# A change to a kernel

A Trainium2 kernel in Tile. Each change is traced through the code before it is run; then its result is given, and at the end why.

## The inputs

From the reference program:

~~~python
D_MODEL = 2048
BATCH = 1
SEQ = 256
DEPTH = 2
N_A_LAYERS = DEPTH // 2
N_B_LAYERS = DEPTH - N_A_LAYERS
CHUNK = 128
A_WIDTH = D_MODEL
A_GROUPS = 8
A_GROUP_DIM = A_WIDTH // A_GROUPS
HEAD_DIM = 64
N_Q_HEADS = D_MODEL // HEAD_DIM
N_KV_HEADS = 4
Q_PER_KV = N_Q_HEADS // N_KV_HEADS
WINDOW = 128
ROPE_THETA = 10000.0
D_FF = 4 * D_MODEL
LN_EPS = 1e-5
DEEPNORM_ALPHA = (2.0 * DEPTH) ** 0.25
DEEPNORM_BETA = (8.0 * DEPTH) ** -0.25
kernel_name = "yoco_sgu_swa_sink_deepnorm_trunk"
_drawn_inputs = setup_inputs
def setup_inputs(seed: int = 0) -> dict:
    key = jax.random.key(seed)
    ks = jax.random.split(key, 20)
    f32 = jnp.float32
    def nrm(k, shape, scale):
        return jax.random.normal(k, shape, f32) * scale
    x = jax.random.normal(ks[0], (BATCH, SEQ, D_MODEL), f32)
    a_w_in = nrm(ks[1], (N_A_LAYERS, D_MODEL, 2 * A_WIDTH), D_MODEL ** -0.5)
    a_b_in = nrm(ks[2], (N_A_LAYERS, 2 * A_WIDTH), 0.02)
    a_ln_v_g = 1.0 + nrm(ks[3], (N_A_LAYERS, A_WIDTH), 0.02)
    a_ln_v_b = nrm(ks[4], (N_A_LAYERS, A_WIDTH), 0.02)
    a_w_s = nrm(ks[5], (N_A_LAYERS, A_GROUPS, CHUNK, CHUNK), CHUNK ** -0.5)
    a_b_s = 1.0 + nrm(ks[6], (N_A_LAYERS, A_GROUPS, CHUNK), 0.1)
    a_w_out = nrm(ks[7], (N_A_LAYERS, A_WIDTH, D_MODEL), DEEPNORM_BETA * A_WIDTH ** -0.5)
    w_k = nrm(ks[8], (D_MODEL, N_KV_HEADS * HEAD_DIM), D_MODEL ** -0.5)
    w_v = nrm(ks[9], (D_MODEL, N_KV_HEADS * HEAD_DIM), DEEPNORM_BETA * D_MODEL ** -0.5)
    kv_w = jnp.concatenate([w_k, w_v], axis=-1)
    kv_b = nrm(ks[10], (2 * N_KV_HEADS * HEAD_DIM,), 0.02)
    b_w_q = nrm(ks[11], (N_B_LAYERS, D_MODEL, N_Q_HEADS * HEAD_DIM), D_MODEL ** -0.5)
    b_b_q = nrm(ks[12], (N_B_LAYERS, N_Q_HEADS * HEAD_DIM), 0.02)
    b_sinks = nrm(ks[13], (N_B_LAYERS, N_Q_HEADS), 1.0)
    b_w_o = nrm(ks[14], (N_B_LAYERS, N_Q_HEADS * HEAD_DIM, D_MODEL),
                DEEPNORM_BETA * (N_Q_HEADS * HEAD_DIM) ** -0.5)
    mlp_w_up = nrm(ks[15], (DEPTH, D_MODEL, D_FF), DEEPNORM_BETA * D_MODEL ** -0.5)
    mlp_w_down = nrm(ks[16], (DEPTH, D_FF, D_MODEL), DEEPNORM_BETA * D_FF ** -0.5)
    ln_g = 1.0 + nrm(ks[17], (DEPTH, 2, D_MODEL), 0.02)
    ln_b = nrm(ks[18], (DEPTH, 2, D_MODEL), 0.02)
    return {"x": x, "a_w_in": a_w_in, "a_b_in": a_b_in, "a_ln_v_g": a_ln_v_g,
            "a_ln_v_b": a_ln_v_b, "a_w_s": a_w_s, "a_b_s": a_b_s, "a_w_out": a_w_out,
            "kv_w": kv_w, "kv_b": kv_b, "b_w_q": b_w_q, "b_b_q": b_b_q,
            "b_sinks": b_sinks, "b_w_o": b_w_o, "mlp_w_up": mlp_w_up,
            "mlp_w_down": mlp_w_down, "ln_g": ln_g, "ln_b": ln_b}
def setup_inputs(seed=0):
    import zlib
    import numpy as np
    out = dict(_drawn_inputs(seed))
    spreads = {}
    factors = {'a_b_in': 8.0,
     'a_ln_v_g': 31.234,
     'a_ln_v_b': 31.882,
     'kv_b': 7.821,
     'b_b_q': 64.0,
     'b_sinks': 8.0,
     'a_b_s': 3.63,
     'b_w_q': 2.919}
    for name, (base, spread) in spreads.items():
        noise = np.random.default_rng([zlib.crc32(name.encode()), seed]).standard_normal(out[name].shape)
        drawn = base * np.exp(spread * noise) if base else spread * noise
        out[name] = __import__('jax').numpy.asarray(drawn.astype(out[name].dtype))
    for name, factor in factors.items():
        out[name] = (out[name] * factor).astype(out[name].dtype)
    return out
~~~

## The kernel

This version passes the check below.

~~~python
from contextlib import ExitStack
from functools import partial
import numpy as np
import concourse.bass as bass
import concourse.tile as tile
from concourse import mybir
from concourse._compat import with_exitstack
from concourse.masks import make_identity
F32 = mybir.dt.float32
F32R = mybir.dt.float32r
AF = mybir.ActivationFunctionType
ALU = mybir.AluOpType
AX = mybir.AxisListType
P = 128
S = 256
NT = S // P
D = 2048
NK = D // P
DFF = 4 * D
NFC = DFF // D
HD = 64
NQH = D // HD
NKV = 4
QPK = NQH // NKV
NG = 8
ALPHA = 4.0 ** 0.25
EPS = 1e-5
NEG = -3.0e38
TILE = 1024
RAW = 4
SLOTS = 5
EXTRA_SLOTS = 5
TAIL_LEAD = 6
TAIL_TURNS = (11, 12, 13, 13)
HEAD_LEAD = 4
HEAD_TURNS = (2, 3, 4, 5)
class Weights:
    def __init__(self, tc, pool, tiles):
        self.tc, self.nc, self.pool, self.tiles = tc, tc.nc, pool, tiles
        self.others = []
        self.borrowed, self.borrowed_from = [], 0
        self.raw, self.parts, self.held = {}, {}, []
        self.n_raw = self.n_split = self.n_used = 0
        self.free = {"w": SLOTS, "extra": 0}
        self.extra, self.extra_end = None, 0
        self.in_order = False
    def lend(self, pool, end):
        self.extra, self.extra_end = pool, end
        self.free["extra"] = EXTRA_SLOTS
    def borrow(self, tile, first):
        self.borrowed, self.borrowed_from = [(tile[:, i, 0], tile[:, i, 1]) for i in range(4)], first
    def _place(self, n):
        if n >= self.borrowed_from and self.borrowed:
            return "borrowed", *self.borrowed.pop(0)
        for kind, pool, bufs in (("extra", self.extra, EXTRA_SLOTS), ("w", self.pool, SLOTS)):
            left = self.extra_end - n
            if self.free[kind] and (0 < left <= EXTRA_SLOTS or left > 2 * EXTRA_SLOTS
                                    if kind == "extra" else not 0 < left <= EXTRA_SLOTS):
                self.free[kind] -= 1
                return kind, *(pool.tile([P, TILE], F32R, tag=f"w_{part}", bufs=bufs, name=f"w_{part}")
                               for part in ("hi", "lo"))
        return None
    def ahead(self, n_split=None):
        nc = self.nc
        n_split = len(self.tiles) if n_split is None else n_split
        while self.n_split < min(n_split, len(self.tiles)):
            place = self._place(self.n_split)
            if place is None:
                break
            kind, hi, lo = place
            self.load(self.n_split + 1)
            raw = self.raw.pop(self.n_split)
            for s in self.pieces(self.n_split):
                nc.scalar.copy(out=hi[:, s], in_=raw[:, s])
                sub = nc.vector.tensor_tensor(out=lo[:, s], in0=raw[:, s], in1=hi[:, s].bitcast(F32),
                                              op=ALU.subtract)
                if self.in_order:
                    self.tc.keep_in_program_order(sub)
            self.parts[self.n_split] = (hi, lo, kind)
            self.n_split += 1
    def pieces(self, n):
        return [slice(0, TILE // 2), slice(TILE // 2, TILE)] if n == 0 else [slice(0, TILE)]
    def load(self, n):
        while self.n_raw < min(n, len(self.tiles)):
            raw = self.pool.tile([P, TILE], F32, tag="w_raw", bufs=RAW, name="w_raw")
            for s in self.pieces(self.n_raw):
                self.dma(raw[:, s], self.tiles[self.n_raw][:, s])
            self.raw[self.n_raw] = raw
            self.n_raw += 1
            if self.others:
                self.dma(*self.others.pop(0))
    def dma(self, out, in_):
        self.tc.keep_in_program_order(self.nc.sync.dma_start(out=out, in_=in_))
    def get(self, ahead=None):
        n = self.n_used
        self.n_used += 1
        self.ahead(None if ahead is None else n + 1 + ahead)
        self.load(self.n_split + RAW)
        hi, lo, kind = self.parts.pop(n)
        self.held.append(kind)
        return hi, lo
    def release(self):
        kind = self.held.pop(0)
        if kind != "borrowed":
            self.free[kind] += 1
@with_exitstack
def trunk(ctx: ExitStack, tc: tile.TileContext, t, out):
    nc = tc.nc
    const = ctx.enter_context(tc.tile_pool(name="const", bufs=1))
    wpool = ctx.enter_context(tc.tile_pool(name="wpool", bufs=1))
    big = ctx.enter_context(tc.tile_pool(name="big", bufs=1))
    bc = ctx.enter_context(tc.tile_pool(name="bc", bufs=2))
    work = ctx.enter_context(tc.tile_pool(name="work", bufs=2))
    small = ctx.enter_context(tc.tile_pool(name="small", bufs=2))
    psum = ctx.enter_context(tc.tile_pool(name="psum", bufs=2, space=bass.MemoryType.PSUM))
    def tiles_of(name):
        w = t[name]
        return [w[i] for i in range(w.shape[0])]
    order = []
    ends = {}
    for name in ("win_v", "win_u", "wout", "mlp0", "kv", "wq", "wo", "mlp1"):
        order += (mlp_order(tiles_of("up" + name[3:]), tiles_of("down" + name[3:]))
                  if name.startswith("mlp") else tiles_of(name))
        ends[name] = len(order)
    weights = Weights(tc, wpool, order)
    ident = const.tile([P, P], F32, name="ident")
    make_identity(nc, ident)
    half = const.tile([P, 1], F32, name="half")
    nc.gpsimd.memset(half, -0.5)
    warm = const.tile([P, 1], F32, name="warm")
    nc.scalar.activation(out=warm, in_=half, func=AF.Gelu)
    zeros = work.tile([P, 512], F32, tag="part", name="zeros")
    nc.vector.memset(zeros, 0.0)
    for n in range(2):
        ps = psum.tile([P, 512], F32, tag="aux", name="ps_w")
        nc.tensor.matmul(out=ps, lhsT=zeros[:, 0:P], rhs=zeros, start=True, stop=True)
    def load_wide(name):
        c = bc.tile([P, D], F32, tag="wide", name=f"b_{name}")
        for s in (slice(0, D // 2), slice(D // 2, D)):
            weights.others.append((c[:, s], t[name][:, s].partition_broadcast(P)))
        return c
    def split(dst_hi, dst_lo, src):
        nc.scalar.copy(out=dst_hi, in_=src)
        nc.vector.tensor_tensor(out=dst_lo, in0=src, in1=dst_hi.bitcast(F32), op=ALU.subtract)
    def row_steps(stat, apart=False):
        if apart:
            ps = [psum.tile([P, 512], F32, tag="mm", name="ps_r") for tok in range(NT)]
        else:
            both = psum.tile([P, NT, 512], F32, tag="mm", name="ps_r")
            ps = [both[:, tok, :] for tok in range(NT)]
        def step(i, tok, hi, lo):
            for j in range(2):
                k = 2 * i + j
                wh, wl = hi[:, j * 512:(j + 1) * 512], lo[:, j * 512:(j + 1) * 512]
                xh = stat[:, k, tok * P:(tok + 1) * P]
                xl = stat[:, k, S + tok * P:S + (tok + 1) * P]
                first, last = k == 0, k == NK - 1
                nc.tensor.matmul(out=ps[tok], lhsT=xh, rhs=wh, start=first, stop=False)
                nc.tensor.matmul(out=ps[tok], lhsT=xh, rhs=wl, start=False, stop=False)
                nc.tensor.matmul(out=ps[tok], lhsT=xl, rhs=wh, start=False, stop=last)
        return ps, [partial(step, i) for i in range(NK // 2)]
    def rows_product(stat, fillers=None):
        ps, steps = row_steps(stat)
        for i, step in enumerate(steps):
            hi, lo = weights.get()
            for tok in range(NT):
                step(tok, hi, lo)
            weights.release()
            if fillers is not None:
                fillers(i)
        return ps
    def col_steps(stat):
        ps = psum.tile([P, 2, 2 * S], F32, tag="mm", name="ps_c")
        def step(i, tok, hi, lo):
            s = slice(0, S) if tok is None else slice(tok * P, (tok + 1) * P)
            def both(a):
                return a if tok is None else a.rearrange("p (h t) -> p h t", h=2)[:, :, s]
            for j in range(4):
                k = 4 * i + j
                for b in range(2):
                    w = slice(j * 256 + b * P, j * 256 + (b + 1) * P)
                    first, last = k == 0, k == NK - 1
                    def high():
                        nc.tensor.matmul(out=both(ps[:, b, :]), lhsT=hi[:, w], rhs=both(stat[:, k, :]),
                                         start=first, stop=last)
                    def low():
                        nc.tensor.matmul(out=ps[:, b, s], lhsT=lo[:, w], rhs=stat[:, k, s],
                                         start=False, stop=False)
                    for half in ((low, high) if last else (high, low)):
                        half()
        return ps, [partial(step, i) for i in range(NK // 4)]
    def cols_product(stat, fillers=None):
        ps, steps = col_steps(stat)
        for i, step in enumerate(steps):
            hi, lo = weights.get()
            step(None, hi, lo)
            weights.release()
            if fillers is not None:
                fillers(i)
        return ps
    turns = []
    def skewed(steps, lead, done=None, turn_at=()):
        held = []
        for i in range(len(steps) + lead):
            if i < len(steps):
                held.append(weights.get(1 if turns else None))
                steps[i](0, *held[-1])
                if i == len(steps) - 1 and done is not None:
                    done(0)
            if i >= lead:
                steps[i - lead](1, *held.pop(0))
                weights.release()
            for _ in range(turn_at.count(i)):
                turns.pop(0)()
        if done is not None:
            done(1)
    def gather_halves(ps, bias=None):
        part = work.tile([P, 2, S], F32, tag="part", name="part")
        if bias is None:
            nc.scalar.copy(out=part, in_=ps[:, :, S:])
        else:
            for b in range(2):
                nc.scalar.activation(out=part[:, b, :], in_=ps[:, b, S:], func=AF.Identity,
                                     bias=bias[:, b:b + 1])
        full = work.tile([P, 2, S], F32, tag="full", name="full")
        nc.vector.tensor_tensor(out=full, in0=ps[:, :, 0:S], in1=part, op=ALU.add)
        return full
    def stats_tile():
        return small.tile([P, NT, 4, 6], F32, tag="stats", name="stats")
    def moments(stats, tok):
        mv = small.tile([P, 2], F32, tag="mv", bufs=4, name="mv")
        nc.vector.bn_aggr(out=mv, in_=stats[:, tok])
        ve = small.tile([P, 1], F32, tag="ve", bufs=4, name="ve")
        nc.vector.tensor_scalar(out=ve, in0=mv[:, 1:2], scalar1=EPS, scalar2=None, op0=ALU.add)
        rstd = small.tile([P, 1], F32, tag="rstd", bufs=4, name="rstd")
        nc.gpsimd.tensor_tensor(out=rstd, in0=ve, in1=half, op=ALU.pow)
        return mv[:, 0:1], rstd
    def norm_rows(acc, stats, g, b, tok, done):
        mu, rstd = moments(stats, tok)
        shift = small.tile([P, 1], F32, tag="shift", bufs=4, name="shift")
        nc.vector.scalar_tensor_tensor(out=shift, in0=mu, scalar=-1.0, in1=rstd,
                                       op0=ALU.mult, op1=ALU.mult)
        for q in (3, 0, 1, 2):
            s = slice(q * 512, (q + 1) * 512)
            a = acc[:, tok, s]
            if q == 3:
                nc.scalar.activation(out=a, in_=a, func=AF.Identity, scale=rstd, bias=shift)
                nc.gpsimd.tensor_tensor(out=a, in0=a, in1=g[:, s], op=ALU.mult)
                nc.gpsimd.tensor_tensor(out=a, in0=a, in1=b[:, s], op=ALU.add)
            else:
                nc.vector.scalar_tensor_tensor(out=a, in0=a, scalar=mu, in1=g[:, s],
                                               op0=ALU.subtract, op1=ALU.mult)
                nc.vector.scalar_tensor_tensor(out=a, in0=a, scalar=rstd, in1=b[:, s],
                                               op0=ALU.mult, op1=ALU.add)
                done(q)
        done(3)
    def norm_transposed(acc, stats, g, b, xT, tok):
        def turn(q):
            pt = psum.tile([P, 4, P], F32, tag="aux", name="pt")
            for k in range(4):
                kk = slice((4 * q + k) * P, (4 * q + k + 1) * P)
                nc.tensor.transpose(out=pt[:, k, :], in_=acc[:, tok, kk], identity=ident)
            kk = slice(4 * q, 4 * q + 4)
            split(xT[:, kk, tok * P:(tok + 1) * P], xT[:, kk, S + tok * P:S + (tok + 1) * P], pt)
        norm_rows(acc, stats, g, b, tok, lambda q: turns.append(partial(turn, q)))
    def residual(acc, ps, n, stats, scale, toks=range(NT)):
        s = slice(n * 512, (n + 1) * 512)
        for tok in toks:
            nc.vector.scalar_tensor_tensor(out=acc[:, tok, s], in0=acc[:, tok, s], scalar=scale,
                                           in1=ps[tok], op0=ALU.mult, op1=ALU.add)
            if stats is not None:
                nc.vector.bn_stats(out=stats[:, tok, n, :], in_=acc[:, tok, s])
    def last_rows(x, stat, stats, scale, norm, norm_turns=True):
        ps, steps = row_steps(stat, apart=True)
        def done(tok):
            weights.in_order = True
            residual(x, ps, 3, stats, scale, [tok])
            norm(tok)
        skewed(steps, TAIL_LEAD, done, TAIL_TURNS if norm_turns else ())
    def borrow(tag, first):
        if first < len(order):
            weights.borrow(big.tile([P, 4, 2, TILE], F32R, tag=tag, name="lent"), first)
    def mlp(x, xT, norm, loads, tags, end):
        stats = stats_tile()
        x_tag, h_tag = tags
        for fc in range(NFC):
            def act(c, ps):
                full = gather_halves(ps)
                nc.vector.scalar_tensor_tensor(out=full, in0=full, scalar=0.0, in1=full,
                                               op0=ALU.max, op1=ALU.mult)
                split(hT[:, 2 * c:2 * c + 2, 0:S], hT[:, 2 * c:2 * c + 2, S:], full)
            c0 = 0
            if fc == 1:
                loads()
            if fc == 0:
                c0 = HEAD_LEAD // 4
                heads = [col_steps(xT) for _ in range(c0)]
                skewed([f for _, steps in heads for f in steps], HEAD_LEAD, turn_at=HEAD_TURNS)
            hT = big.tile([P, NK, 2 * S], F32R, tag=h_tag, name="hT")
            if fc == 0:
                for c in range(c0):
                    act(c, heads[c][0])
            for c in range(c0, NK // 2):
                act(c, cols_product(xT))
                if c == 2:
                    weights.in_order = False
            if fc == NFC - 1:
                borrow(x_tag, end)
            for n in range(4):
                st = stats if fc == NFC - 1 else None
                scale = ALPHA if fc == 0 else 1.0
                if n == 3 and fc == NFC - 1:
                    last_rows(x, hT, st, scale, partial(norm, stats, hT), end < len(order))
                else:
                    residual(x, rows_product(hT), n, st, scale)
    cos = const.tile([P, S], F32, name="cos")
    sin = const.tile([P, S], F32, name="sin")
    bk = const.tile([P, 2], F32, name="bk")
    bq = const.tile([P, NK], F32, name="bq")
    bvv = const.tile([P, NKV * HD], F32, name="bvv")
    sink = const.tile([P, NQH], F32, name="sink")
    mask = const.tile([P, 2 * P], F32, name="mask")
    nc.gpsimd.memset(mask, 0.0)
    nc.gpsimd.affine_select(out=mask, in_=mask, compare_op=ALU.is_gt, fill=NEG, base=0,
                            pattern=[[1, 2 * P]], channel_multiplier=-1)
    nc.gpsimd.affine_select(out=mask, in_=mask, compare_op=ALU.is_ge, fill=NEG, base=P,
                            pattern=[[-1, 2 * P]], channel_multiplier=1)
    x = big.tile([P, NT, D], F32, tag="xa", name="x")
    xT = big.tile([P, NK, 2 * S], F32R, tag="A", name="xT")
    with tc.tile_pool(name="gating", bufs=1) as gp:
        raw = gp.tile([P, NK, S], F32, tag="uT", name="raw")
        for q in range(8):
            for k in ([slice(0, 1), slice(1, 2)] if q == 0 else [slice(2 * q, 2 * q + 2)]):
                weights.dma(raw[:, k, :], t["xT"][:, k, :])
                if k.start == 0:
                    weights.load(1)
                split(xT[:, k, 0:S], xT[:, k, S:], raw[:, k, :])
            weights.ahead(q + 1)
            weights.load(q + 2)
        bv = gp.tile([P, NK, S], F32, tag="uT", name="bv").rearrange("p k s -> p (k s)")
        for n in range(4):
            s = slice(n * 512, (n + 1) * 512)
            weights.others.append((bv[:, s], t["b_in_v"][:, s].partition_broadcast(P)))
        bs = gp.tile([P, NG * P], F32, name="bs")
        wsT = gp.tile([P, NG, P], F32, name="wsT")
        lnv_g = bc.tile([P, D], F32, tag="wide", name="lnv_g")
        lnv_b = bc.tile([P, D], F32, tag="wide", name="lnv_b")
        bu = gp.tile([P, NK], F32, name="bu")
        weights.others.append((wsT, t["w_sT"]))
        for w, name in ((lnv_g, "lnv_g"), (lnv_b, "lnv_b")):
            for s in (slice(0, D // 2), slice(D // 2, D)):
                weights.others.append((w[:, s], t[name][:, s].partition_broadcast(P)))
        weights.others.append((bu, t["b_in_u"]))
        weights.others.append((bs, t["b_s"].partition_broadcast(P)))
        for b in range(NT):
            for s in (slice(0, D // 2), slice(D // 2, D)):
                weights.others.append((x[:, b, s], t["x"][b * P:(b + 1) * P, s]))
        weights.others += [(cos, t["cos"]), (sin, t["sin"]), (bk, t["b_k"]), (bq, t["b_q"]),
                           (bvv, t["b_v"].partition_broadcast(P)),
                           (sink, t["sinks"].partition_broadcast(P))]
        v = gp.tile([P, NT, D], F32, name="v")
        vstats = stats_tile()
        for n in range(4):
            ps = rows_product(xT)
            if n == 1:
                nc.gpsimd.affine_select(out=wsT, in_=wsT, compare_op=ALU.is_ge, fill=0.0, base=0,
                                        pattern=[[0, NG], [1, P]], channel_multiplier=-1)
            s = slice(n * 512, (n + 1) * 512)
            for tok in range(NT):
                tmp = work.tile([P, 512], F32, tag="part", name="tmp")
                nc.vector.tensor_tensor(out=tmp, in0=ps[tok], in1=bv[:, s], op=ALU.add)
                nc.scalar.activation(out=v[:, tok, s], in_=tmp, func=AF.Gelu)
                nc.vector.bn_stats(out=vstats[:, tok, n, :], in_=v[:, tok, s])
        def norm_v():
            for tok in range(NT):
                mu, rstd = moments(vstats, tok)
                for q in range(4):
                    s = slice(q * 512, (q + 1) * 512)
                    nc.vector.scalar_tensor_tensor(out=v[:, tok, s], in0=v[:, tok, s], scalar=mu,
                                                   in1=lnv_g[:, s], op0=ALU.subtract, op1=ALU.mult)
                    nc.vector.scalar_tensor_tensor(out=v[:, tok, s], in0=v[:, tok, s], scalar=rstd,
                                                   in1=lnv_b[:, s], op0=ALU.mult, op1=ALU.add)
        uT = gp.tile([P, NK, S], F32, tag="uT", name="uT")
        yT = big.tile([P, NK, 2 * S], F32R, tag="B", name="yT")
        def gate(g):
            ps = psum.tile([P, 2, NT, P], F32, tag="aux", name="ps_g")
            for b in range(2):
                for c in range(NT):
                    d = (2 * g + b) * P
                    nc.tensor.matmul(out=ps[:, b, c, :], lhsT=v[:, c, d:d + P], rhs=wsT[:, g, :],
                                     start=True, stop=True)
            sg = work.tile([P, 2 * NT, P], F32, tag="part", name="sg")
            nc.vector.tensor_tensor(
                out=sg, in0=ps.rearrange("p b c i -> p (b c) i"),
                in1=bs[:, g * P:(g + 1) * P].unsqueeze(1).to_broadcast([P, 2 * NT, P]), op=ALU.add)
            y = work.tile([P, 2, S], F32, tag="full", name="y")
            nc.vector.tensor_tensor(out=y, in0=sg.rearrange("p (b c) i -> p b (c i)", b=2),
                                    in1=uT[:, 2 * g:2 * g + 2, :], op=ALU.mult)
            split(yT[:, 2 * g:2 * g + 2, 0:S], yT[:, 2 * g:2 * g + 2, S:], y)
        for c in range(NK // 2):
            ps = cols_product(xT)
            full = gather_halves(ps)
            for b in range(2):
                kk = 2 * c + b
                nc.scalar.activation(out=uT[:, kk, :], in_=full[:, b, :], func=AF.Gelu,
                                     bias=bu[:, kk:kk + 1])
            if c == 0:
                norm_v()
            if c >= 2:
                gate(c - 2)
        gate(6)
        gate(7)
    stats = stats_tile()
    g0, b0 = load_wide("ln_g00"), load_wide("ln_b00")
    with tc.tile_pool(name="extra0", bufs=1) as extra:
        weights.lend(extra, ends["mlp0"])
        borrow("A", ends["wout"])
        for n in range(3):
            residual(x, rows_product(yT), n, stats, ALPHA)
        last_rows(x, yT, stats, ALPHA, lambda tok: norm_transposed(x, stats, g0, b0, yT, tok))
        kept = []
        def norm(stats, hT, tok):
            kept[2:] = [hT]
            norm_transposed(x, stats, *kept, tok)
        mlp(x, yT, norm, lambda: kept.extend((load_wide("ln_g01"), load_wide("ln_b01"))),
            ("B", "A"), ends["mlp0"])
        xT = kept[2]
    with tc.tile_pool(name="attn", bufs=2) as attn:
        def rope(ps, bias, out_, scale):
            full = gather_halves(ps, bias)
            swap = attn.tile([P, 2, S], F32, tag="swap", name="swap")
            for q in range(4):
                src, dst = slice((q ^ 1) * 32, (q ^ 1) * 32 + 32), slice(q * 32, q * 32 + 32)
                if q % 2:
                    nc.scalar.copy(out=swap[dst], in_=full[src])
                else:
                    nc.vector.tensor_copy(out=swap[dst], in_=full[src])
            both = [P, 2, S]
            for a, table in ((full, cos), (swap, sin)):
                nc.vector.scalar_tensor_tensor(out=a, in0=a, scalar=scale,
                                               in1=table.unsqueeze(1).to_broadcast(both),
                                               op0=ALU.mult, op1=ALU.mult)
            nc.vector.tensor_tensor(out=out_, in0=full, in1=swap, op=ALU.add)
        kr = attn.tile([P, 2, S], F32, bufs=1, name="kr")
        psk, steps = col_steps(xT)
        psv = psum.tile([P, NT, 512], F32, tag="mm", name="ps_v")
        def v_step(i, tok, hi, lo):
            for j in range(4):
                k = 4 * i + j
                wh, wl = hi[:, j * 256:(j + 1) * 256], lo[:, j * 256:(j + 1) * 256]
                o = psv[:, tok, 0:256]
                xh = xT[:, k, tok * P:(tok + 1) * P]
                xl = xT[:, k, S + tok * P:S + (tok + 1) * P]
                first, last = k == 0, k == NK - 1
                nc.tensor.matmul(out=o, lhsT=xh, rhs=wh, start=first, stop=False)
                nc.tensor.matmul(out=o, lhsT=xh, rhs=wl, start=False, stop=False)
                nc.tensor.matmul(out=o, lhsT=xl, rhs=wh, start=False, stop=last)
        skewed(steps, 4, turn_at=HEAD_TURNS)
        for i in range(NK // 4):
            hi, lo = weights.get()
            for tok in range(NT):
                v_step(i, tok, hi, lo)
            weights.release()
        weights.in_order = False
        rope(psk, bk, kr, 1.0)
        kT = attn.tile([P, NKV, S], F32, bufs=1, name="kT")
        for g in range(NKV):
            src = kr[(g % 2) * HD:(g % 2 + 1) * HD, g // 2, :]
            nc.vector.tensor_copy(out=kT[0:HD, g, :], in_=src)
            nc.scalar.copy(out=kT[HD:P, g, :], in_=src)
        vv = attn.tile([P, NT, NKV * HD], F32, bufs=1, name="vv")
        nc.vector.tensor_tensor(out=vv, in0=psv[:, :, 0:256],
                                in1=bvv.unsqueeze(1).to_broadcast([P, NT, NKV * HD]), op=ALU.add)
        oT = big.tile([P, NK, 2 * S], F32R, tag="B", name="oT")
        def attention(g, qT):
            units = [(0, 0, 8, 1), (1, 0, 4, 2), (1, 4, 4, 2)]
            st = {}
            def scores(u):
                n, h0, nh, nb = units[u]
                sc = psum.tile([P, 1024], F32, tag="aux", name="sc")
                w = nb * P
                for h in range(h0, h0 + nh):
                    r = slice((h % 2) * HD, (h % 2 + 1) * HD)
                    i = (h % 2) * (nh // 2) + (h - h0) // 2
                    nc.tensor.matmul(out=sc[:, i * w:(i + 1) * w],
                                     lhsT=qT[r, h // 2, n * P:(n + 1) * P], rhs=kT[r, g, 0:w],
                                     start=True, stop=True)
                p = attn.tile([P, nh, w], F32, tag="p", name="p")
                m = mask[:, 2 * P - w:].unsqueeze(1).to_broadcast([P, nh, w])
                nc.vector.tensor_tensor(out=p, in0=sc.rearrange("p (h k) -> p h k", h=nh), in1=m,
                                        op=ALU.add)
                sk = sink[:, g * QPK + h0:g * QPK + h0 + nh].rearrange("p (j r) -> p r j", r=2)
                top = small.tile([P, nh], F32, tag="top", bufs=3, name="top")
                nc.vector.reduce_max(out=top, in_=p, axis=AX.X)
                top2 = top.rearrange("p (r j) -> p r j", r=2)
                nc.vector.tensor_tensor(out=top2, in0=top2, in1=sk, op=ALU.max)
                es = small.tile([P, nh], F32, tag="es", bufs=3, name="es")
                nc.vector.tensor_tensor(out=es.rearrange("p (r j) -> p r j", r=2), in0=sk, in1=top2,
                                        op=ALU.subtract)
                nc.vector.tensor_scalar(out=top, in0=top, scalar1=-1.0, scalar2=None, op0=ALU.mult)
                den = small.tile([P, nh], F32, tag="den", bufs=3, name="den")
                for i in range(nh):
                    nc.scalar.activation(out=p[:, i, :], in_=p[:, i, :], func=AF.Exp,
                                         bias=top[:, i:i + 1], accum_out=den[:, i:i + 1])
                nc.scalar.activation(out=es, in_=es, func=AF.Exp)
                rinv = small.tile([P, nh], F32, tag="rinv", bufs=3, name="rinv")
                nc.vector.tensor_tensor(out=rinv, in0=den, in1=es, op=ALU.add)
                nc.vector.reciprocal(out=rinv, in_=rinv)
                st["p", u], st["rinv", u] = p, rinv
            def flip(u):
                n, h0, nh, nb = units[u]
                p = st["p", u]
                ps = psum.tile([P, 8, P], F32, tag="aux", name="ps_p")
                for i in range(nh):
                    for b in range(nb):
                        nc.tensor.transpose(out=ps[:, i * nb + b, :], in_=p[:, i, b * P:(b + 1) * P],
                                            identity=ident)
                pT = attn.tile([P, 8, P], F32, tag="pT", name="pT")
                nc.scalar.copy(out=pT[:, 0:4, :], in_=ps[:, 0:4, :])
                nc.vector.tensor_copy(out=pT[:, 4:8, :], in_=ps[:, 4:8, :])
                st["pT", u] = pT
            def values(u):
                n, h0, nh, nb = units[u]
                pT = st["pT", u]
                if h0 == 0:
                    st["o", n] = attn.tile([P, QPK, HD], F32, tag="o", name="o")
                ps = psum.tile([P, nh, HD], F32, tag="aux", name="ps_o")
                for h in range(nh):
                    i = (h % 2) * (nh // 2) + h // 2
                    for b in range(nb):
                        nc.tensor.matmul(out=ps[:, h, :], lhsT=pT[:, i * nb + b, :],
                                         rhs=vv[:, b, g * HD:(g + 1) * HD],
                                         start=b == 0, stop=b == nb - 1)
                r = st["rinv", u].rearrange("p (r j) -> p j r", r=2)
                nc.vector.tensor_tensor(
                    out=st["o", n][:, h0:h0 + nh, :].rearrange("p (j r) d -> p j r d", r=2),
                    in0=ps.rearrange("p (j r) d -> p j r d", r=2),
                    in1=r.unsqueeze(3).to_broadcast([P, nh // 2, 2, HD]), op=ALU.mult)
            def turn(n):
                ps = psum.tile([P, 4, P], F32, tag="aux", name="ps_t")
                o = st["o", n].rearrange("p h d -> p (h d)")
                for b in range(4):
                    nc.tensor.transpose(out=ps[:, b, :], in_=o[:, b * P:(b + 1) * P], identity=ident)
                s = slice(n * P, (n + 1) * P)
                split(oT[:, 4 * g:4 * g + 4, s], oT[:, 4 * g:4 * g + 4, S + n * P:S + (n + 1) * P], ps)
            return [lambda: scores(0), lambda: scores(1), lambda: flip(0), lambda: scores(2),
                    lambda: values(0), lambda: flip(1), lambda: turn(0), lambda: values(1),
                    lambda: flip(2), lambda: values(2), lambda: turn(1)]
        g0, b0 = load_wide("ln_g10"), load_wide("ln_b10")
        steps = []
        def do_step(_):
            for _ in range(2):
                if steps:
                    steps.pop(0)()
        for g in range(NKV):
            qT = attn.tile([P, 4, S], F32, tag="qT", name="qT")
            for c in range(2):
                ps = cols_product(xT, do_step)
                rope(ps, bq[:, 4 * g + 2 * c:4 * g + 2 * c + 2], qT[:, 2 * c:2 * c + 2, :], HD ** -0.5)
            while steps:
                steps.pop(0)()
            steps = attention(g, qT)
        stats = stats_tile()
        residual(x, rows_product(oT, do_step), 0, stats, ALPHA)
    extra = ctx.enter_context(tc.tile_pool(name="extra1", bufs=1))
    weights.lend(extra, ends["mlp1"])
    borrow("A", ends["wo"])
    for n in range(1, 3):
        residual(x, rows_product(oT), n, stats, ALPHA)
    last_rows(x, oT, stats, ALPHA, lambda tok: norm_transposed(x, stats, g0, b0, oT, tok))
    wide = []
    def norm_out(stats, hT, tok):
        def store(q):
            s = slice(q * 512, (q + 1) * 512)
            nc.sync.dma_start(out=out[tok * P:(tok + 1) * P, s], in_=x[:, tok, s])
        norm_rows(x, stats, *wide, tok, store)
    mlp(x, oT, norm_out, lambda: wide.extend((load_wide("ln_g11"), load_wide("ln_b11"))),
        ("B", "A"), ends["mlp1"])
def mlp_order(up, down):
    n_up, n_down = len(up) // NFC, len(down) // NFC
    order = []
    for fc in range(NFC):
        order += up[fc * n_up:(fc + 1) * n_up] + down[fc * n_down:(fc + 1) * n_down]
    return order
def row_tiles(w):
    k, n = w.shape
    return w.reshape(k // 256, 2, P, n // 512, 512).transpose(3, 0, 2, 1, 4).reshape(-1, P, TILE)
def col_tiles(w):
    k, n = w.shape
    return w.reshape(k // 512, 4, P, n // 256, 256).transpose(3, 0, 2, 1, 4).reshape(-1, P, TILE)
def by_partition(v):
    return v.reshape(-1, P).T
def tables():
    f32 = np.float32
    freq = f32(10000.0) ** (-np.arange(0, HD, 2, dtype=f32) / f32(HD))
    ang = np.arange(S, dtype=f32)[:, None] * freq[None, :]
    cos, sin = np.cos(ang).T, np.sin(ang).T
    return np.concatenate([cos] * 4).astype(f32), np.concatenate([-sin, sin] * 2).astype(f32)
def layout(i):
    a = {k: np.asarray(v) for k, v in i.items()}
    x = a["x"][0]
    d = {"x": x, "xT": x.reshape(S, NK, P).transpose(2, 1, 0)}
    d["win_v"], d["win_u"] = row_tiles(a["a_w_in"][0][:, D:]), col_tiles(a["a_w_in"][0][:, :D])
    d["wout"] = row_tiles(a["a_w_out"][0])
    kv, kb = a["kv_w"], NKV * HD
    d["kv"] = np.concatenate([col_tiles(kv[:, :kb]), col_tiles(kv[:, kb:])])
    d["wq"], d["wo"] = col_tiles(a["b_w_q"][0]), row_tiles(a["b_w_o"][0])
    for l in range(2):
        d[f"up{l}"] = col_tiles(a["mlp_w_up"][l])
        d[f"down{l}"] = np.concatenate(
            [row_tiles(a["mlp_w_down"][l][fc * D:(fc + 1) * D]) for fc in range(NFC)])
    d["b_in_v"], d["b_in_u"] = a["a_b_in"][:, D:], by_partition(a["a_b_in"][0, :D])
    d["lnv_g"], d["lnv_b"] = a["a_ln_v_g"], a["a_ln_v_b"]
    d["b_s"] = a["a_b_s"].reshape(1, NG * P)
    d["w_sT"] = a["a_w_s"][0].transpose(2, 0, 1)
    g, b = a["ln_g"], a["ln_b"]
    for l in range(2):
        for s in range(2):
            d[f"ln_g{l}{s}"], d[f"ln_b{l}{s}"] = g[l, s][None], b[l, s][None]
    d["cos"], d["sin"] = tables()
    d["b_k"], d["b_v"] = by_partition(a["kv_b"][:kb]), a["kv_b"][None, kb:]
    d["b_q"] = by_partition(a["b_b_q"][0])
    d["sinks"] = a["b_sinks"]
    return {k: np.ascontiguousarray(v) for k, v in d.items()}
def kernel(**inputs):
    import concourse.bacc as bacc
    from concourse.bass_utils import run_bass_kernel_spmd
    arrays = layout(inputs)
    nc = bacc.Bacc("TRN2", target_bir_lowering=False, num_devices=1)
    t = {k: nc.dram_tensor(f"in_{k}", v.shape, mybir.dt.from_np(v.dtype), kind="ExternalInput").ap()
         for k, v in arrays.items()}
    out = nc.dram_tensor("out", (S, D), F32, kind="ExternalOutput").ap()
    with tile.TileContext(nc) as tc:
        trunk(tc, t, out)
    r = run_bass_kernel_spmd(nc, [{f"in_{k}": v for k, v in arrays.items()}], core_ids=[0])
    return r.results[0]["out"].reshape(1, S, D)
~~~

## The check

Each version is built for the chip and then run in the instruction-level simulator with its race detector on. The run must end, and the outputs must be finite and agree with the reference within bounds. A version can fail by a data race, a semaphore race, a deadlock, NaN or inf, wrong values, a read of memory that it has not written, or a refusal by the build. The simulator fills memory that was never written with NaN and refuses most reads of bytes that still belong to an earlier tile. Tile gives a tile its slot at its first write; tiles of one tag take their slots in the order in which the code first writes them, while other ready work may be reordered; a deadlock over slots is found when the kernel is built. The race detector takes semaphore waits and drains, with what follows from them, as order. Queue order serves between TensorE's matmuls and transposes, except in the row-tile case below; on another engine it does not order a compute instruction's write after an earlier compute instruction's read, whatever the distance. It also counts as data races, when nothing orders them, two engines on one PSUM bank and 32-partition quadrant, reads included; two matmuls from different row tiles of one tiling mode into one bank and quadrant; and two Pool instructions in which different Q7 cores both read or both write the same 16 partitions, the cores being counted from each operand's start partition. A wait on an engine's compute instruction covers its earlier compute instructions. Most reads of SBUF or PSUM bytes last written under another tensor's name are refused, padding included.

## Change 1, to the kernel above

~~~diff
--- before.py
+++ after.py
@@ -426,9 +426,9 @@
             ("B", "A"), ends["mlp0"])
         xT = kept[2]
     with tc.tile_pool(name="attn", bufs=2) as attn:
-        def rope(ps, bias, out_, scale):
+        def rope(ps, bias, scale):
             full = gather_halves(ps, bias)
-            swap = attn.tile([P, 2, S], F32, tag="swap", name="swap")
+            swap = attn.tile([P, 2, S], F32, tag="swap", bufs=1, name="swap")
             for q in range(4):
                 src, dst = slice((q ^ 1) * 32, (q ^ 1) * 32 + 32), slice(q * 32, q * 32 + 32)
                 if q % 2:
@@ -440,8 +440,8 @@
                 nc.vector.scalar_tensor_tensor(out=a, in0=a, scalar=scale,
                                                in1=table.unsqueeze(1).to_broadcast(both),
                                                op0=ALU.mult, op1=ALU.mult)
-            nc.vector.tensor_tensor(out=out_, in0=full, in1=swap, op=ALU.add)
-        kr = attn.tile([P, 2, S], F32, bufs=1, name="kr")
+            nc.vector.tensor_tensor(out=full, in0=full, in1=swap, op=ALU.add)
+            return full
         psk, steps = col_steps(xT)
         psv = psum.tile([P, NT, 512], F32, tag="mm", name="ps_v")
         def v_step(i, tok, hi, lo):
@@ -462,12 +462,16 @@
                 v_step(i, tok, hi, lo)
             weights.release()
         weights.in_order = False
-        rope(psk, bk, kr, 1.0)
-        kT = attn.tile([P, NKV, S], F32, bufs=1, name="kT")
-        for g in range(NKV):
-            src = kr[(g % 2) * HD:(g % 2 + 1) * HD, g // 2, :]
-            nc.vector.tensor_copy(out=kT[0:HD, g, :], in_=src)
-            nc.scalar.copy(out=kT[HD:P, g, :], in_=src)
+        kr = rope(psk, bk, 1.0)
+        kT = attn.tile([P, 2, NKV, S], F32R, bufs=1, name="kT")
+        for h in range(2):
+            src = kr[h * HD:(h + 1) * HD]
+            for other in (h, 1 - h):
+                r = slice(other * HD, (other + 1) * HD)
+                nc.scalar.copy(out=kT[r, 0, h::2, :], in_=src)
+                nc.vector.tensor_tensor(out=kT[r, 1, h::2, :], in0=src,
+                                        in1=kT[h * HD:(h + 1) * HD, 0, h::2, :].bitcast(F32),
+                                        op=ALU.subtract)
         vv = attn.tile([P, NT, NKV * HD], F32, bufs=1, name="vv")
         nc.vector.tensor_tensor(out=vv, in0=psv[:, :, 0:256],
                                 in1=bvv.unsqueeze(1).to_broadcast([P, NT, NKV * HD]), op=ALU.add)
@@ -480,11 +484,11 @@
                 sc = psum.tile([P, 1024], F32, tag="aux", name="sc")
                 w = nb * P
                 for h in range(h0, h0 + nh):
-                    r = slice((h % 2) * HD, (h % 2 + 1) * HD)
                     i = (h % 2) * (nh // 2) + (h - h0) // 2
-                    nc.tensor.matmul(out=sc[:, i * w:(i + 1) * w],
-                                     lhsT=qT[r, h // 2, n * P:(n + 1) * P], rhs=kT[r, g, 0:w],
-                                     start=True, stop=True)
+                    for part in range(2):
+                        nc.tensor.matmul(out=sc[:, i * w:(i + 1) * w],
+                                         lhsT=qT[:, h, n * P:(n + 1) * P], rhs=kT[:, part, g, 0:w],
+                                         start=part == 0, stop=part == 1)
                 p = attn.tile([P, nh, w], F32, tag="p", name="p")
                 m = mask[:, 2 * P - w:].unsqueeze(1).to_broadcast([P, nh, w])
                 nc.vector.tensor_tensor(out=p, in0=sc.rearrange("p (h k) -> p h k", h=nh), in1=m,
@@ -553,10 +557,16 @@
                 if steps:
                     steps.pop(0)()
         for g in range(NKV):
-            qT = attn.tile([P, 4, S], F32, tag="qT", name="qT")
+            qT = attn.tile([P, QPK, S], F32R, tag="qT", bufs=1, name="qT")
             for c in range(2):
                 ps = cols_product(xT, do_step)
-                rope(ps, bq[:, 4 * g + 2 * c:4 * g + 2 * c + 2], qT[:, 2 * c:2 * c + 2, :], HD ** -0.5)
+                q = rope(ps, bq[:, 4 * g + 2 * c:4 * g + 2 * c + 2], HD ** -0.5)
+                for h in range(2):
+                    heads = slice(4 * c + h, 4 * c + 4, 2)
+                    r, other = (slice(i * HD, (i + 1) * HD) for i in (h, 1 - h))
+                    nc.scalar.copy(out=qT[r, heads, :], in_=q[r])
+                    nc.vector.tensor_tensor(out=qT[other, heads, :], in0=q[r],
+                                            in1=qT[r, heads, :].bitcast(F32), op=ALU.subtract)
             while steps:
                 steps.pop(0)()
             steps = attention(g, qT)
~~~

### Trace

1. Hunks in diff order.
   - `rope` loses `out_`. Its `swap` tag goes to `bufs=1`. The final add writes `full` in place and returns it, and the tile `kr` is removed.
   - K side: `kr` is now rope's `full`. `kT` becomes F32R `[P, 2, NKV, S]`, filled by two ScalarE copies and two VectorE subtracts per `h`.
   - `scores`: each head gets two 128-row F32R matmuls (`part` 0 and 1) into the same `sc` columns, in place of one 64-row F32 matmul.
   - Q side: `qT` becomes F32R `[P, QPK, S]` with `bufs=1`, filled per `c` and `h` by a copy and a subtract.

2. Space in `attn`, bytes per partition. `swap` goes from 2 x 2048 to 2048 (−2048). `kr` goes (−2048). `kT` grows from 4 x 256 x 4 = 4096 to 8192 (+4096). `qT` goes from 2 x 4096 to 1 x 8192 (0). The net change is 0 bytes. PSUM tags and sizes are untouched.

3. Does rope's result survive in `full`? It lives in `work`, tag "full", two slots. After `kr = rope(psk, bk, 1.0)` the next "full" allocation is in the first Q rope, after all four reads of `kr` per `h` in code order. In the Q loop each `q` is read out before the next rope is called. `attention` allocates p, pT, o, small and PSUM tiles, never "full". Each new "full" therefore waits only for reads already issued, and those depend on nothing later.

4. The in-place add `out=full, in0=full, in1=swap` has its output exactly on its input. It is a two-tensor VectorE op, which by the Trainium skill's VectorE page has no two-port mode, so there is no half-split overlap. Both inputs start at partition 0.

5. `swap` with one slot: the copies in call n+1 first write it after call n's final add has been issued. Each add waits only for its own `scalar_tensor_tensor` results. Tile's release dependency orders the ScalarE and VectorE writes after that add, and no cycle can form.

6. K indices by hand. `psk` block b, partition p, holds head 2b + p//64.
   - For h=0, `src = kr[0:64]` is `[64, 2, 256]`, heads 0 and 2. `kT[r, 0, 0::2, :]` selects g = 0, 2, shape `[64, 2, 256]`.
   - For h=1, `kr[64:128]` holds heads 1 and 3, and `1::2` selects 1, 3.
   - In the old code head g came from half g%2 and block g//2, the same mapping.

7. Who writes `in1=kT[h * HD:(h + 1) * HD, 0, h::2, :]` before it is read? In `for other in (h, 1 - h)` the first trip has other = h, so the ScalarE copy fills exactly that region before the first subtract. The second trip reads the same region again while its own copy writes the opposite half. After both h, all four heads on both halves are filled in planes 0 and 1: 8 copies and subtracts covering 2 planes x 2 halves x 2 head sets. The cross-engine read after write is tracked by Tile.

8. Legality of these operands. Both inputs of the subtract start at h x 64, so in one quadrant, and the held-instruction hang the VectorE page describes needs inputs in different quadrants. The output starts at 0 or 64 and moves 64 partitions. The later dimensions (step 512 elements for two heads, then 256 unit) stay within the partition row, as the skill's SBUF page requires. `bitcast(F32)` is 4 bytes to 4 bytes. Copies and subtracts write F32R outputs, so each matmul operand is produced in the type it is read as.

9. Q indices. Rope block b of call c holds heads 4c + 2b + half. For c=0, h=1, `slice(1, 4, 2)` gives heads 1 and 3, against `q[64:128]` of shape `[64, 2, 256]`. For c=1, h=0, `slice(4, 8, 2)` gives 4 and 6; for h=1, `slice(5, 8, 2)` gives 5 and 7. The high part lands on half h and the low part on half 1−h. Across c and h every byte of the eight heads is written. The subtract reads `qT[r, heads, :]`, written by the copy just before it, and both of its inputs start at the same partition.

10. Does the contraction give q·k? For head h (local), 128 rows hold q_hi on half h%2 and q_lo on the other. Plane 0 has k_hi on both halves, so part 0 sums q_hi·k_hi + q_lo·k_hi. Plane 1 has k_lo on both, so part 1 adds q_hi·k_lo + q_lo·k_lo. The total is (q_hi + q_lo)·(k_hi + k_lo), with no term missing or doubled. `HD ** -0.5` is applied inside rope before the split. Each low part is a remainder kept at reduced precision, so the error is second order.

11. PSUM groups. For unit 0, w=128: head 0 goes to i=0, columns 0–127; head 1 to i=4, columns 512–639 in the second bank; head 7 to i=7, columns 896–1023. For units 1 and 2, w=256: heads at i=0, 2, 1, 3, and no slot crosses column 512. `start` on part 0 clears the whole bank's bits, as the skill's PSUM page says, but the earlier heads in that bank have already had both parts issued and their data is kept. Part 1 then finds its own columns set and adds. Matmuls complete in program order, and all now use rows 0–127, so no pair of row tiles meets in a bank.

12. Can the single `qT` slot deadlock? In group 1, c=0, `cols_product` has `NK // 4` = 4 turns and `do_step` pops two each, so 8 of 11 steps are issued before the rope. The list has scores at positions 0, 1 and 3, so every reader of the old `qT` precedes the new tile's first write. For group 3 it is the same. For the last group, steps run inside `rows_product`, and no new `qT` follows.

13. Could those readers themselves wait on the new write? `scores(2)` needs an "aux" slot and a "p" slot. These are freed by the earlier softmax, `flip(0)` and transposes of the same group, none of which touches the new `qT`. The "mm" tile of `cols_product` is released by `gather_halves`, before any write to `qT`. The wait runs one way only, and the write after read across engines is carried by the tile's release.

14. Names. `attention(g, qT)` binds its tile as a parameter, so rebinding `qT` does not move old closures. The trunk-level `h`, `r`, `other`, `src` and `q` are read by no closure that takes them from trunk; `rope`, `scores` and the norms assign or receive their own. The generator for `r, other` is consumed at once. `kT` and `vv` are bound once.

15. Weighing. No fault has followed from the steps. The riskiest new access is the write into the one-slot `qT` at `nc.scalar.copy(out=qT[r, heads, :], in_=q[r])`, closed by `do_step` issuing all three score steps first and by the tile release. Next comes the low-part subtract across halves, closed by the order `(h, 1 - h)`. The remaining doubt is builder acceptance of stepped slices and half-shifted subtract outputs, for which the printed lines show no refusal. The forecast is a pass.

Verdict before the run: it passes the check (chance of passing: 91 in 100).

### Result

The version passed the check.

## Why change 1 passed

A near version read memory that it had not written, or went out of bounds:

~~~text
RuntimeError: Attempt to read data for sbuf tensor kT_8266 (id: 1251) accessed memory that's potentially conflicting with
  - w_hi_7707 (line 60, id: 1196)
  - w_hi_7725 (line 60, id: 1205)
~~~

From that version to this one:

~~~diff
--- before.py
+++ after.py
@@ -467,5 +467,5 @@
         for h in range(2):
             src = kr[h * HD:(h + 1) * HD]
-            for other in range(2):
+            for other in (h, 1 - h):
                 r = slice(other * HD, (other + 1) * HD)
                 nc.scalar.copy(out=kT[r, 0, h::2, :], in_=src)
~~~

The place that the near version breaks is the K split. The subtract reads `in1=kT[h * HD:(h + 1) * HD, 0, h::2, :]`, always on half h, while the copy beside it writes half `other`. The line `for other in (h, 1 - h):` makes the first trip copy into half h, so those bytes are written under the name `kT` before either subtract reads them.

The near version has `for other in range(2):`. For h=0 the order is the same, 0 then 1. For h=1 its first trip copies into partitions 0 to 63, and its subtract then reads partitions 64 to 127, plane 0, heads 1 and 3. The h=0 trips wrote only heads 0 and 2 there, so nothing had written those bytes as `kT`. The message fits: a read of `kT_8266` meets bytes of `w_hi_7707` and `w_hi_7725`, weight tiles. That they come from the ended `extra0` pool is likely; the message does not name the pool. The deciding rule, that most reads of bytes last written under another tensor's name are refused, is the check's, and the message reports such a read.

The one-slot `qT` also holds: eight steps, all three `scores` among them, are issued before the next `qT` is first written.

On a chip. No chip run of this version is shown, and a pass in the simulator leaves that open.

The trace in hindsight. The forecast was right. Step 7 decided it: it asked who writes the subtract's `in1` first and closed on the order `(h, 1 - h)`. Step 12 closed the `qT` slot with a correct count, 4 turns of two steps.

Step 14's "`kT` and `vv` are bound once" holds, since both stand outside the loops. Step 8's "moves 64 partitions" is true only of the trips with `other` equal to `1 - h`; in the other trips the output stays on its inputs' partitions, which is legal too. 

Step 15 ranked the `qT` slot above the K subtract; the near run shows the K order is where a small edit fails. The result settles step 15's doubt about "stepped slices and half-shifted subtract outputs": the build accepted them. Step 10's "second order" error rested on the split's precision, which no printed line states; the values were within bounds.

To carry over. When a high/low split is written to both partition halves and the subtract reads the high part back from one fixed half, check for every trip that the copy into that half comes first, head set by head set.
